# Decoder step: convolution and pooling mixer, output projection, routed experts

A Trainium2 kernel in raw Bass, and a series of changes to it. Each change is traced through the code, then its result is given.

The kernel projects 288 tokens into value, gate and pooling channels, convolves and normalises the gated values, sums the pooling channels over windows, and projects both through `wout`. It then routes every token to experts, whose gate, up and down matmuls run in pairs, and an overflow loop takes what exceeds an expert's 64 rows. The sync queue streams weights into `wsl`, `wgu` and `wdn`; the tensor engine multiplies into eight PSUM banks; the scalar, vector and Pool engines evacuate, combine and scatter. Many intermediate tensors are overlapping views of one `arena`. Ordering between engines is by hand-counted semaphores: a producer increments one on completion, and each consumer waits for the exact count that its block, group or expert needs.

## The inputs

The reference program's inputs, by name, type and shape:

~~~text
x_prompt: float32 [1, 256, 2048]
x_sample: float32 [8, 4, 2048]
state_conv: float32 [1, 8, 30, 1024]
state_pool: float32 [1, 8, 15, 1024]
g_mix: float32 [1, 2048]
w_in: float32 [1, 2048, 3072]
w_dw: float32 [1, 31, 1024]
b_dw: float32 [1, 1024]
ln_g: float32 [1, 1024]
ln_b: float32 [1, 1024]
w_pool: float32 [1, 4, 256, 256]
pool_scale: float32 [1, 1024]
w_out: float32 [1, 2048, 2048]
g_ffn: float32 [1, 2048]
w_rg: float32 [1, 2048, 4]
b_rg: float32 [1, 4]
w_re: float32 [1, 2048, 32]
b_re: float32 [1, 32]
w_gate: float32 [1, 32, 2048, 512]
w_up: float32 [1, 32, 2048, 512]
w_down: float32 [1, 32, 512, 2048]
g_final: float32 [2048]
~~~

## The kernel

This version passes the check below. Parts that the changes do not touch are left out, as marked.

~~~python
import concourse.bass as bass
from concourse import mybir
from contextlib import ExitStack
F32 = mybir.dt.float32
I32 = mybir.dt.int32
ALU = mybir.AluOpType
ACT = mybir.ActivationFunctionType
AXX = mybir.AxisListType.X
P = 128
D = 2048
KT = D // P
SEQ, NSEQ, SLEN = 256, 8, 4
NS = NSEQ * SLEN
NTOK = SEQ + NS
TS = (128, 128, 32)
T0 = (0, 128, 256)
TT = len(TS)
LANDING = (2, 0, 1)
assert sum(TS) == NTOK and T0[2] == SEQ and TS[2] == NS
QC = D // 4
CT = 8
DC = CT * P
W, HC = 31, 30
PERC = 2 * W + 4
HP = 15
AEXT = HC + NTOK
ULINE = HP + SEQ + NSEQ * (HP + SLEN)
SM0 = HP + SEQ
NE, NG, EG = 32, 4, 8
FE = 512
NR = NG + NE
EPS = 1e-6
BIG = 1e30
BLK = 64
CAP = 64
OVP = (2 * NTOK // CAP + 1) // 2
PAIRS = NE // 2
NBLK = 2 * (PAIRS + OVP)
PAD = 4096
AWAKE_START = (7, 4, 2)
AWAKE_SCALE = 8
HISTB = (4, 6, 7, 5, 4, 6)
AWAKE_ROUTE = (4, 2)
ROWB = (2, 3, 4, 0, 1)
SELB = (0, 1, 7, 0)
PARTB = ((0, 1, 6, 7), (4, 5, 2, 3))
GU_WORDS = KT * 2 * FE
WD_WORDS = (FE // P) * D
O_HT = 0
O_UL = O_HT + KT * NTOK
O_HIST = O_UL + CT * ULINE
O_ST = O_HIST + CT * NSEQ * HC
O_PROW = O_ST + CT * NTOK
O_AW = O_PROW + DC
O_HW = O_AW + 2 * AEXT
O_ACC = O_HW + 2 * NSEQ * (HC + SLEN)
O_VW = O_ACC + 2 * NTOK
O_SG = O_VW + 2 * NTOK
assert O_SG + 2 * NTOK <= GU_WORDS and CT * NTOK <= GU_WORDS - O_AW
O_MIX = GU_WORDS
O_WDR = O_MIX + CT * NTOK
O_WS = O_HIST
assert 4 * ULINE <= CT * NSEQ * HC
O_YC = O_MIX + KT * NTOK
O_AK = O_YC + CT * NTOK
AK = HC + NS
UK = HP + NS
O_UK = O_AK + CT * AK
# ... lines 69 to 71 left out
WSLOT = KT * 2 * P
class Chain:
    def __init__(self, engine, sem):
        self.engine, self.sem, self.base, self.n = engine, sem, 0, 0
    def step(self, ins):
        ins.then_inc(self.sem, 1)
        self.n += 1
    def link(self, ins):
        self.step(ins)
        self.engine.wait_ge(self.sem, self.base + self.n)
    def loop(self, i, per):
        self.start, self.per = self.base + self.n, per
        self.base, self.n = self.start + i * per, 0
    def end(self, times):
        assert self.n == self.per, (self.n, self.per)
        self.base, self.n = self.start + times * self.per, 0
def hybrid_decoder_step(nc, x_prompt, x_sample, state_conv, state_pool, g_mix, w_in, w_dw, b_dw, ln_g, ln_b,
# ... lines 89 to 91 left out
    with ctx:
        def sb(name, shape, dt=F32):
            return ctx.enter_context(nc.sbuf_tensor(name, shape, dt))
        def sem(name):
            return ctx.enter_context(nc.semaphore(name))
        yexp_dram = nc.dram_tensor("expert_rows", [NTOK * 4, D // 2], F32).ap()
# ... lines 98 to 173 left out
        ps = [ctx.enter_context(nc.psum_tensor(f"bank{b}", [P, 512], F32)) for b in range(8)]
        def words(t, off, n, parts=P):
            return t[0:parts, off:off + n]
        def dyn(t, off, n, parts=P):
            return t[0:parts, bass.DynSlice(off, n)]
        nmean, lnv, lnr, lnt = (words(lns, a * NTOK, NTOK) for a in range(4))
        ylast = words(lns, 0, D // 2)
        hT = words(arena, O_HT, KT * NTOK).rearrange("p (k t) -> p k t", k=KT)
        uline = words(arena, O_UL, CT * ULINE).rearrange("p (j t) -> p j t", j=CT)
        crow = words(arena, O_ST, 2 * DC, 120).rearrange("p (a c) -> p a c", a=2)
        prow = words(arena, O_PROW, DC, 120)
        prod = words(arena, O_ST, 2 * NS * W).rearrange("p (c t w) -> p c t w", c=2, t=NS)
        sT = words(arena, O_ST, CT * NTOK).rearrange("p (j t) -> p j t", j=CT)
        aw = words(arena, O_AW, 2 * AEXT).rearrange("p (c t) -> p c t", c=2)
        hw = words(arena, O_HW, 2 * NSEQ * (HC + SLEN)).rearrange("p (c s t) -> p c s t", c=2, s=NSEQ)
        acc = words(arena, O_ACC, 2 * NTOK).rearrange("p (c t) -> p c t", c=2)
        vw = words(arena, O_VW, 2 * NTOK).rearrange("p (c t) -> p c t", c=2)
        sg = words(arena, O_SG, 2 * NTOK).rearrange("p (c t) -> p c t", c=2)
# ... lines 192 to 233 left out
        wr_in = sem("wr_in")
        bias_in = sem("bias_in")
        gfin_in = sem("gfin_in")
        half_in = sem("half_in")
        slot_in = [sem(f"slot_in{a}") for a in range(2)]
        first_in = sem("first_in")
        gu_in = [sem(f"gu_in{c}") for c in range(2)]
        wd_in = [[sem(f"wd_in{s}{h}") for h in range(2)] for s in range(2)]
        st_out = sem("st_out")
        old_out = sem("old_out")
        y_out = [sem(f"y_out{s}") for s in range(2)]
        fin_out = sem("fin_out")
        prod_ready = sem("prod_ready")
# ... lines 247 to 354 left out
        COL = 2 * P
        @block.sync
        def _(sp):
# ... lines 358 to 360 left out
            sp.dma_start(wsl[0][:, 0:KT // 2, :], win[:, 0:KT // 2, 0:COL]).then_inc(half_in, 16)
            sp.dma_start(wsl[0][:, KT // 2:KT, :], win[:, KT // 2:KT, 0:COL]).then_inc(slot_in[0], 16)
            sp.dma_start(wsl[1], win[:, :, DC:DC + COL]).then_inc(slot_in[1], 16)
            with sp.Fori(1, 4) as g:
                for a in range(2):
                    sp.wait_ge(vg_mm, 4 * g + 2 * a - 2)
                    sp.dma_start(wsl[a], win[:, :, bass.DynSlice(g * COL + a * DC, COL)]).then_inc(slot_in[a], 16)
            for c in range(4):
                sp.wait_ge(vg_mm if c < 2 else u_mm, 14 + 2 * c if c < 2 else 2 * c - 2)
                sp.dma_start(wsl[c % 2], win[:, :, 2 * DC + (3 - c) * COL:2 * DC + (4 - c) * COL]).then_inc(slot_in[c % 2], 16)
            sp.wait_ge(u_mm, 6)
            sp.dma_start(wsl[0][:, 0:CT, :], wpool).then_inc(slot_in[0], 16)
            def load_gu(e, c, g, s=0):
                k = 2 if s == 1 and c == 0 else 8 * c
                w = (wgate, wup)[g][:, bass.DynSlice(e, 1), k:8 * c + 8, :].rearrange("p o k f -> p (o k f)")
                sp.dma_start(wgu[:, c, g, k - 8 * c:8, :].rearrange("p k f -> p (k f)"), w).then_inc(gu_in[c], 16)
            def load_first(e):
                for g, src in ((0, wgate), (1, wup)):
                    w = src[:, bass.DynSlice(e, 1), 0:2, :].rearrange("p o k f -> p (o k f)")
                    sp.dma_start(wgu_first[:, g, :, :].rearrange("p k f -> p (k f)"), w).then_inc(first_in, 16)
            def load_wd_part(e, s, h, j):
                w = wdown[:, bass.DynSlice(e, 1), h, j, :].rearrange("p o d -> p (o d)")
                sp.dma_start(wdn[s][h][:, j * D:(j + 1) * D], w).then_inc(wd_in[s][h], 16)
            def load_wd(e, s, h):
                w = wdown[:, bass.DynSlice(e, 1), h, :, :].rearrange("p o j d -> p (o j d)")
                sp.dma_start(wdn[s][h], w).then_inc(wd_in[s][h], 16)
            for c in range(8):
                if c == 0:
                    sp.wait_ge(u_mm, CT)
                elif c == 1:
                    sp.wait_ge(wp_mm, CT)
                else:
                    sp.wait_ge(o_mm, 2 * c - 2)
                sp.dma_start(wsl[(c + 1) % 2], wout[:, :, c * COL:(c + 1) * COL]).then_inc(slot_in[(c + 1) % 2], 16)
                if c == 1:
                    sp.wait_ge(st_out, 16 * 4)
# ... lines 397 to 399 left out
                if c == 6:
                    sp.wait_ge(mix_ready, CT)
                    load_wd_part(0, 0, 1, 1)
            sp.wait_ge(o_mm, KT - 2)
            load_wd_part(1, 1, 1, 0)
            load_wd_part(1, 1, 1, 1)
            sp.wait_ge(o_mm, KT)
            load_first(1)
            for h, j in ((0, 0), (0, 1), (1, 0)):
                load_wd_part(0, 0, h, j)
            for j in range(2):
                sp.wait_ge(row_mm, 2 * TT * (j + 1))
                load_wd_part(1, 1, 0, j)
            def gate_up(e, n, s):
                for c in range(2):
                    sp.wait_ge(gu_used, 4 * n + 2 * c - 2)
                    for g in range(2):
                        load_gu(e, c, g, s)
            def first_gate_up(e, n):
                sp.wait_ge(gu_used, 4 * n - 7)
                load_first(e)
            def down(e, n, s):
                for h in range(2):
                    sp.wait_ge(wd_used, 4 * n + 2 * h - 6)
                    load_wd(e, s, h)
            def next_weights(e):
                gate_up(e, e, 1)
                down(e + 1, e + 1, 0)
                gate_up(e + 1, e + 1, 0)
                first_gate_up(e + 2, e + 2)
            with sp.Fori(0, PAIRS - 2) as i:
                next_weights(2 * i + 1)
                down(2 * i + 3, 2 * i + 3, 1)
            next_weights(NE - 3)
            gate_up(NE - 1, NE - 1, 1)
            down(NE - 1, NE - 1, 1)
            sp.wait_ge(over_ready, 1)
            n_over = sp.value_load(eid_i[0:1, 2 * OVP:2 * OVP + 1], min_val=0, max_val=2 * OVP)
            with sp.If(n_over > 0):
                with sp.Fori(0, OVP) as j:
                    for s in range(2):
# ... lines 441 to 445 left out
                    for s in range(2):
                        sp.wait_ge(y_out[s], 16 * (PAIRS + j) + 16 - 16 * s)
                        sp.sem_inc(scattered, 1)
            by_token = yexp_dram.rearrange("(t c) d -> t (c d)", c=4)
            for h in range(2):
                sp.wait_ge(wd_in[1][h], 16 * (PAIRS - 1) + 32)
            sp.wait_ge(zero_out, 16)
            for s in range(2):
                sp.wait_ge(y_out[s], 16 * (PAIRS - s))
            sp.wait_ge(gu_used, 4 * (NE - 1) + 2)
            for t in range(2):
                for c in range(2):
                    sp.dma_start(yg[:, t, c, :], by_token[T0[t]:T0[t] + P, c * D:(c + 1) * D]).then_inc(yg_in[t][c], 16)
            sp.wait_ge(gu_used, 4 * NE)
            for c in range(2):
                sp.dma_start(yq[:, c, :], by_token[SEQ:NTOK, c * D:(c + 1) * D].rearrange("t (q d) -> q t d", q=4)).then_inc(yq_in[c], 16)
            sp.wait_ge(yq_in[1], 16)
            sp.dma_start(gfin, g_final[None, :].to_broadcast([P, D])).then_inc(gfin_in, 16)
            sp.dma_start(gfq, g_final.rearrange("(q o d) -> q o d", q=4, o=1).to_broadcast([4, NS, QC])).then_inc(gfin_in, 16)
            sp.wait_ge(out_ready, 1)
            sp.dma_start(y_prompt[0, 0:P, :], yg[:, 0, 0, :]).then_inc(fin_out, 16)
# ... lines 467 to 474 left out
        def _(pe):
            def stay_awake(n, bank=1):
                for _ in range(n):
                    pe.matmul(ps[bank][:, 0:P], ones[:, :], ones[:, :], start=True, stop=True)
# ... lines 479 to 496 left out
            def taps_and_states():
# ... lines 498 to 510 left out
                for b in range(2):
# ... lines 512 to 515 left out
                    last.then_inc(hist_mm, 1)
            def dense(bank, a, cc, rhs, order=range(KT), late=None, each=None, between=None):
                for n, k in enumerate(order):
                    if each:
                        pe.wait_ge(each, k + 1)
                    if late and n == KT // 2:
                        pe.wait_ge(*late)
                    if between and n == KT // 2:
                        between()
                    last = pe.matmul(ps[bank][:, 0:NTOK], wsl[a][:, k, cc * P:(cc + 1) * P], rhs[:, k, :],
                                     start=(n == 0), stop=(n == KT - 1))
                return last
            pe.wait_ge(half_in, 16)
            for cc in range(2):
                dense(cc, 0, cc, hT, late=(slot_in[0], 16) if cc == 0 else None, each=hT_ready if cc == 0 else None).then_inc(vg_mm, 1)
            taps_and_states()
            pe.wait_ge(slot_in[1], 16)
            for cc in range(2):
                dense(2 + cc, 1, cc, hT).then_inc(vg_mm, 1)
            pe.wait_ge(v_evac, 2)
            with pe.Fori(1, 4) as g:
                for a in range(2):
                    pe.wait_ge(slot_in[a], 16 * g + 16)
                    if a:
                        pe.wait_ge(v_evac, 2 * g + 1)
                    for cc in range(2):
                        dense(2 * a + cc, a, cc, hT).then_inc(vg_mm, 1)
                pe.wait_ge(v_evac, 2 * g + 2)
            def channel_sum(bank, parts):
                for j in range(2):
                    last = pe.matmul(ps[bank][:, 0:NTOK], ones[:, :], parts[:, j, :], start=(j == 0), stop=(j == 1))
                return last
            def pool_inputs(m):
                c, r = m % 2, m // 2
                pe.wait_ge(slot_in[c], 16 * (5 + r))
                if r == 0:
                    pe.wait_ge(v_evac if c == 0 else g_evac, CT)
                else:
                    pe.wait_ge(u_evac[c], 2)
                for cc in range(2):
                    dense(2 * c + cc, c, cc, hT).then_inc(u_mm, 1)
            pool_inputs(0)
            pool_inputs(1)
            pool_inputs(2)
            pe.wait_ge(sum_ready, 1)
            channel_sum(4, sqw[:, 4:6, :]).then_inc(sum_mm, 1)
            pool_inputs(3)
            pe.wait_ge(sq_ready, 1)
            channel_sum(5, sqw[:, 0:2, :]).then_inc(sumsq_mm, 1)
            pe.wait_ge(keep_ready, CT // 2)
            pe.wait_ge(hist_ready, 6)
            for b in range(2):
                for j in range(4 * b, 4 * b + 4):
                    last = pe.transpose(ps[6 + b][0:AK, (j % 4) * P:(j % 4 + 1) * P], ak[:, j, :], ident[:, :])
                last.then_inc(st_mm, 1)
            pe.wait_ge(u_evac[0], 4)
            pe.wait_ge(u_evac[1], 4)
            for b in range(2):
                for j in range(4 * b, 4 * b + 4):
                    last = pe.transpose(ps[2 + b][0:UK, (j % 4) * P:(j % 4 + 1) * P], uk[:, j, :], ident[:, :])
                last.then_inc(st_mm, 1)
            pe.wait_ge(slot_in[0], 16 * 7)
            pe.wait_ge(nmean_ready, 1)
            pe.wait_ge(var_ready, 1)
            for i in range(CT):
                g, dd = NG - 1 - i // 2, i % 2
                pe.wait_ge(s_ready, 2 * (i // 2) + 2)
                if i >= 2:
                    pe.wait_ge(wp_ready, i - 1)
                for a in range(2):
                    last = pe.matmul(ps[4 + i % 2][:, 0:NTOK], wsl[0][:, 2 * g + a, dd * P:(dd + 1) * P], sT[:, 2 * g + a, :],
                                     start=(a == 0), stop=(a == 1))
                last.then_inc(wp_mm, 1)
            pe.wait_ge(wp_ready, CT)
            pooled_first = tuple(range(CT, KT)) + tuple(range(CT))
            def router(n):
                for j in range(2):
                    pe.wait_ge(x1_ready[j], n + 1)
                    last = pe.matmul(ps[5][BLK * j:BLK * j + NR, 0:NTOK], wr3[:, 2 * n + j, :], xTk[:, 2 * n + j, :],
                                     start=False, stop=(n == KT // 2 - 1))
                return last
            def square_sums(parts):
                for part in parts:
                    for t in range(TT):
                        pe.matmul(ps[7][0:TS[t], t:t + 1], part[:, T0[t]:T0[t] + TS[t]], ones[:, 0:1], start=False, stop=False)
            def first_squares():
                pe.matmul(ps[7][:, 0:TT], zero[:, :], ones[:, 0:TT], start=True, stop=False)
                pe.wait_ge(sq_added, KT // 2 - 1)
                pe.wait_ge(x1_squared, KT // 2)
                square_sums((sq_sum[:, 0, :], sq_sum[:, 1, :], sq_pair[1][:, 0, :]))
            def token_rows(i):
                o, t = i // TT, i % TT
                if i >= len(ROWB):
                    pe.wait_ge(row_evac, i - len(ROWB) + 1)
                for q in range(4):
                    last = pe.transpose(ps[ROWB[i % len(ROWB)]][0:TS[t], q * P:(q + 1) * P],
                                        xTk[:, 4 * o + q, T0[t]:T0[t] + TS[t]], ident[:, :])
                last.then_inc(row_mm, 1)
            for n in range(KT):
                a = 1 - n % 4 // 2
                if n % 2 == 0:
                    pe.wait_ge(slot_in[a], 16 * (n // 4) + (16 * 7 if a else 16 * 8))
                if n >= 2:
                    pe.wait_ge(x1_ready[n % 2], n // 2)
                if n == 0:
                    dense(0, a, 0, mixT, order=pooled_first, late=(mix_ready, CT)).then_inc(o_mm, 1)
                    pe.wait_ge(st_ready, 4)
                    pe.wait_ge(wrs_ready, 1)
                    pe.matmul(ps[5][:, 0:NTOK], zero[:, :], mixT[:, 0, :], start=True, stop=False)
                else:
                    dense(n % 2, a, n % 2, mixT, between=first_squares if n == KT - 1 else None).then_inc(o_mm, 1)
                if n >= 2 and n % 2 == 0:
                    router(n // 2 - 1)
            token_rows(0)
            router(KT // 2 - 1).then_inc(router_mm, 1)
            pe.wait_ge(x1_squared, KT // 2 + 1)
            square_sums((sq_pair[1][:, 1, :],))
            pe.matmul(ps[7][:, 0:TT], zero[:, :], ones[:, 0:TT], start=False, stop=True).then_inc(norm_mm, 1)
            token_rows(1)
            token_rows(2)
# ... lines 636 to 658 left out
            def select(m, b):
                if b == 0:
                    pe.wait_ge(hot_ready, m + 1)
                if b == 3:
                    pe.wait_ge(xgT_ready, 4 * m + 1)
                for k in range(4 * b, 4 * b + 4):
                    for t in range(TT):
                        last = pe.matmul(ps[SELB[b]][:, (k % 4) * P:(k % 4 + 1) * P], x1r[:, t, k * P:(k + 1) * P], hot[:, t, :],
                                         start=(t == 0), stop=(t == TT - 1))
                last.then_inc(xgT_mm, 1)
            def pair(i, first=False, ahead=True, last=False):
                for s in range(2):
                    n = 2 * i + s
                    for c in range(4):
                        if first and s == 0:
                            for b in ((0, 1), (), (2, 3), ())[c]:
                                select(0, b)
                        if s == 0:
                            pe.wait_ge(xgT_ready, 4 * i + c + 1)
                        if c % 2 == 0:
                            pe.wait_ge(gu_in[c // 2], 32 * n + 32)
                        if s == 1 and c == 0:
                            pe.wait_ge(first_in, 32 * i + 32)
                        for k in range(4 * c, 4 * c + 4):
                            w = wgu_first[:, :, k, :] if s == 1 and k < 2 else wgu[:, k // 8, :, k % 8, :]
                            for h in range(2):
                                mm = pe.matmul(ps[4 + s][BLK * h:BLK * (h + 1), :], xgT[:, k, BLK * s:BLK * (s + 1)],
                                                 w[:, :, 256 * h:256 * (h + 1)], start=(k == 0), stop=(k == KT - 1))
                        mm.then_inc(gu_used, 1)
                    if first and s == 1:
                        pe.wait_ge(dst_ready, 2)
                    if ahead:
                        for b in ((0,), (1, 2, 3))[s] if first else (2 * s, 2 * s + 1):
                            select(i + 1, b)
                    if last and s == 0:
                        pe.wait_ge(last_ready, 1)
                        for t in range(TT):
                            ins = pe.transpose(ps[7][:, T0[t]:T0[t] + TS[t]], last_hot[0][0:TS[t], t, :], ident[0:TS[t], 0:TS[t]])
                        ins.then_inc(last_mm, 1)
                    pe.wait_ge(a_ready, n + 1)
                    for j in range(2):
                        mm = pe.transpose(ps[6][:, j * P:(j + 1) * P], a_sb[:, j * P:(j + 1) * P], ident[:, :])
                    mm.then_inc(at_mm, 1)
                    pe.wait_ge(aT_ready, n + 1)
                    def down(q, m):
                        half, j = q // 2, q % 2
                        for h in range(2):
                            mm = pe.matmul(ps[2 + m][BLK * h:BLK * (h + 1), :],
                                           aT[:, j * P + BLK * half:j * P + BLK * (half + 1)],
                                           wdn[s][half][:, j * D + 1024 * h + 512 * m:j * D + 1024 * h + 512 * (m + 1)],
                                           start=(q == 0), stop=(q == 3))
                        return mm
                    if last and s == 1:
                        for m in range(2):
                            for q in range(4):
# ... lines 714 to 716 left out
                                if m == 1:
                                    mm.then_inc(wd_used, 1)
                                elif q == 3:
                                    mm.then_inc(last_down, 1)
                    else:
                        for q in range(4):
                            if q % 2 == 0:
                                pe.wait_ge(wd_in[s][q // 2], 16 * i + 32)
                            down(q, 0)
                            down(q, 1).then_inc(wd_used, 1)
                    if first and s == 0:
                        pe.wait_ge(oh_ready, 1)
                        for c in range(2 * TT):
                            pe.matmul(ps[7][:, 0:NBLK], ohw[0:TS[c % TT], c, :], ohb[0:TS[c % TT], c, :], start=(c == 0), stop=(c == 2 * TT - 1))
                        for c in range(2 * TT):
                            mm = pe.matmul(ps[7][:, BLK:BLK + NBLK], ohw[0:TS[c % TT], c, :], ohg[0:TS[c % TT], c, :], start=(c == 0), stop=(c == 2 * TT - 1))
                        mm.then_inc(tab_mm, 1)
            pair(0, first=True)
            with pe.Fori(1, PAIRS - 1) as i:
                pair(i)
            pe.wait_ge(over_ready, 1)
            n_over = pe.value_load(eid_i[0:1, 2 * OVP:2 * OVP + 1], min_val=0, max_val=2 * OVP)
            pair(PAIRS - 1, ahead=False, last=True)
            with pe.If(n_over > 0):
                with pe.Fori(0, OVP) as j:
                    for b in range(4):
                        select(PAIRS + j, b)
                    pair(PAIRS + j, ahead=False)
            pe.wait_ge(lastT_ready, 1)
            for t in range(2):
                if t == 1:
                    pe.wait_ge(act_over, 1)
                    pe.wait_ge(first_sum, 1)
                    pe.wait_ge(yg_in[1][1], 16)
                for m in range(2):
# ... lines 752 to 755 left out
                    for h in range(2):
                        pe.matmul(ps[PARTB[t][2 * m + h]][:, :], lastT[BLK * h:BLK * (h + 1), T0[t]:T0[t] + P],
                                  ylast[BLK * h:BLK * (h + 1), 512 * m:512 * (m + 1)], start=(t == 0), stop=True).then_inc(part_mm, 1)
            pe.wait_ge(yq_in[1], 16)
            pe.wait_ge(part_added, 1)
# ... lines 761 to 766 left out
            pe.wait_ge(part_added, 2)
            pe.matmul(ps[1][:, 0:TT], same_token[:, :], ssb[:, :], start=True, stop=True).then_inc(total_mm, 1)
        @block.scalar
        def _(act):
# ... lines 771 to 780 left out
            act.wait_ge(act_in, 1)
            act.activation(sq[:, :], va[:, :], ACT.Sqrt).then_inc(sqrt_done, 1)
            act.wait_ge(pvT_mm, 1)
            act.copy(pvT[:, :], ps[7][:, 0:64]).then_inc(pvT_ready, 1)
            def values(g):
                for cc in range(2):
                    act.wait_ge(vg_mm, 4 * g + cc + 1)
                    act.copy(vw[:, cc, :], ps[cc][:, 0:NTOK]).then_inc(v_evac, 1)
            def gates(g):
                for cc in range(2):
                    act.wait_ge(vg_mm, 4 * g + cc + 3)
                    act.activation(sg[:, cc, :], ps[2 + cc][:, 0:NTOK], ACT.Sigmoid).then_inc(g_evac, 1)
                act.wait_ge(glu_ready, 2 * g + 2)
            values(0)
            act.wait_ge(wdT_mm, 1)
            act.copy(wdT3[:, :, 0:W], ps[5][:, 0:256].rearrange("p (j w) -> p j w", j=CT)[:, :, 0:W]).then_inc(wdT_ready, 1)
            act.wait_ge(pvT_ready, 1)
            act.copy(wdT3[:, :, W:32].rearrange("p j o -> p (j o)"), pbd).then_inc(wdT_ready, 1)
            for b in range(4):
                act.wait_ge(hist_mm, b + 1)
# ... lines 801 to 808 left out
            with act.Fori(1, 4) as g:
                values(g)
                gates(g)
            def pool_line(n):
                c, j = n % 4, CT - 2 - 2 * (n // 2) + n % 2
                act.wait_ge(u_mm, n + 1)
                act.copy(uline[:, j, HP:SM0], ps[c][:, 0:SEQ])
                act.copy(uk[:, j, :], ps[c][:, SEQ - HP:NTOK])
                act.copy(uline[:, j, SM0:ULINE].rearrange("p (s t) -> p s t", s=NSEQ)[:, :, HP:HP + SLEN],
                         ps[c][:, SEQ:NTOK].rearrange("p (s t) -> p s t", s=NSEQ)).then_inc(u_evac[c // 2], 1)
            for n in range(6):
                pool_line(n)
            act.wait_ge(sum_mm, 1)
            act.activation(nmean[:, :], ps[4][:, 0:NTOK], ACT.Copy, scale=-1.0 / DC).then_inc(nmean_ready, 1)
            act.wait_ge(centred, 1)
            act.activation(words(arena, O_AW, CT * NTOK), words(arena, O_YC, CT * NTOK), ACT.Square).then_inc(squared, 1)
            pool_line(6)
            pool_line(7)
            act.wait_ge(var_ready, 1)
            act.activation(lnr[:, :], lnv[:, :], ACT.Sqrt).then_inc(sqrt_done, 1)
            for i in range(CT):
                act.wait_ge(wp_mm, i + 1)
                j = CT - 2 - 2 * (i // 2) + i % 2
                act.activation(mixT[:, CT + j, :], ps[4 + i % 2][:, 0:NTOK], ACT.Copy, scale=pps[:, j:j + 1]).then_inc(wp_ready, 1)
            act.activation(silu_table[:, :], ones[:, 0:1], ACT.Silu)
            act.wait_ge(yn_ready, 1)
            for j in range(CT):
                act.activation(mixT[:, j, :], yc[:, j, :], ACT.Silu, bias=plb[:, j:j + 1], scale=plg[:, j:j + 1]).then_inc(mix_ready, 1)
            for n, (b, r) in enumerate(((6, AK), (7, AK), (2, UK), (3, UK))):
                act.wait_ge(st_mm, n + 1)
                act.copy(strow[0:r, n // 2, (n % 2) * 512:(n % 2 + 1) * 512], ps[b][0:r, :]).then_inc(st_ready, 1)
            act.wait_ge(st_ready, 4)
            act.dma_start(conv_p[0, 0], strow[0:HC, 0, :]).then_inc(st_out, 16)
            act.dma_start(conv_s[0, :, HC - SLEN:HC, :], strow[HC:AK, 0, :]).then_inc(st_out, 16)
# ... lines 843 to 845 left out
            def token_square(n, j0, j1):
                for j in range(j0, j1):
                    act.wait_ge(x1_ready[j], n + 1)
                if n >= 2:
                    act.wait_ge(sq_added, n - 1)
                act.activation(sq_pair[n % 2][:, j0:j1, :], xTk[:, 2 * n + j0:2 * n + j1, :], ACT.Square).then_inc(x1_squared, 1)
            def token_rows(i):
                o, t = i // TT, i % TT
                act.wait_ge(row_mm, i + 1)
                act.copy(x1p[0:TS[t], t, 32 * o:32 * o + 32, :],
                         ps[ROWB[i % len(ROWB)]][0:TS[t], :].rearrange("r (p k) -> r p k", k=KT)).then_inc(row_evac, 1)
# ... lines 857 to 861 left out
            act.wait_ge(act_in, 2)
            act.activation(sq[:, :], va[:, :], ACT.Sqrt).then_inc(sqrt_done, 1)
            for i in range(1, 4 * TT):
                token_rows(i)
# ... lines 866 to 870 left out
            for q in range(4):
                act.copy(x1q[NS * q:NS * (q + 1), :].rearrange("r (p k) -> r p k", k=KT), x1p[0:NS, 2, 32 * q:32 * (q + 1), :]).then_inc(x1q_ready, 1)
            def pair(i, first=False, last=False):
                for s in range(2):
                    n = 2 * i + s
                    if not (last and s == 1):
                        act.wait_ge(ysb_free[s], i + 1)
                    act.wait_ge(gu_used, 4 * n + 4)
                    act.activation(sl_sb[:, :], ps[4 + s][:, 0:256], ACT.Silu).then_inc(sl_ready, 1)
                    act.wait_ge(at_mm, n + 1)
                    act.copy(aT[:, :], ps[6][:, 0:256]).then_inc(aT_ready, 1)
                    if first and s == 0:
                        act.wait_ge(dst_ready, 2)
                    if last and s == 1:
                        act.wait_ge(zero_out, 16)
                        act.wait_ge(last_down, 1)
                        act.activation(ylast[:, 0:512], ps[2][:, :], ACT.Copy, scale=dyn(wslot, n, 1)).then_inc(y0_ready, 1)
                        act.wait_ge(wd_used, 4 * n + 4)
                        act.activation(ylast[:, 512:1024], ps[3][:, :], ACT.Copy, scale=dyn(wslot, n, 1)).then_inc(y1_ready, 1)
                    else:
                        act.wait_ge(wd_used, 4 * n + 4)
                        act.activation(ysb[:, s, 0:512], ps[2][:, :], ACT.Copy, scale=dyn(wslot, n, 1)).then_inc(y0_ready, 1)
            pair(0, first=True)
            with act.Fori(1, PAIRS - 1) as i:
# ... lines 895 to 903 left out
            def root(n, a, b):
                act.wait_ge(act_in, 5 + n)
                act.activation(sq[:, a:b], va[:, a:b], ACT.Sqrt).then_inc(sqrt_done, 1)
# ... lines 907 to 920 left out
            def rsqrt(v, root, r, tmp, n):
                dve.wait_ge(sqrt_done, n)
                link(dve.reciprocal(r, root))
                link(dve.tensor_tensor(tmp, r, r, ALU.mult))
                link(dve.scalar_tensor_tensor(out=tmp, in0=tmp, scalar=-0.5, in1=v, op0=ALU.mult, op1=ALU.mult))
                link(dve.scalar_tensor_tensor(out=r, in0=tmp, scalar=1.5, in1=r, op0=ALU.add, op1=ALU.mult))
# ... lines 927 to 995 left out
            def add_squares(n):
                dve.wait_ge(x1_squared, n + 1)
                if n == 1:
                    dve.tensor_tensor(sq_sum, sq_pair[0], sq_pair[1], ALU.add).then_inc(sq_added, 2)
                else:
                    dve.wait_ge(sq_added, n)
                    dve.tensor_tensor(sq_sum, sq_sum, sq_pair[n % 2], ALU.add).then_inc(sq_added, 1)
# ... lines 1003 to 1020 left out
            def over(a, n):
                return a.to_broadcast([P, TT, n])
# ... lines 1023 to 1028 left out
            def first(onehot, values, top, tmp, n, iota, mark=ALU.is_equal):
                link(dve.tensor_tensor(tmp, values, over(top, n), ALU.is_equal))
                link(dve.scalar_tensor_tensor(out=tmp, in0=tmp, scalar=-64.0, in1=iota, op0=ALU.mult, op1=ALU.add))
                link(dve.tensor_reduce(ix[:, :, :], tmp, AXX, ALU.min))
                link(dve.scalar_tensor_tensor(out=onehot, in0=iota, scalar=-64.0, in1=over(ix[:, :, :], n), op0=ALU.add, op1=mark))
# ... lines 1034 to 1059 left out
            def inputs(m, b):
                dve.wait_ge(xgT_mm, 4 * m + b + 1)
                dve.tensor_tensor(xgT[:, 4 * b:4 * b + 4, :], ps[SELB[b]][:, :].rearrange("p (k s) -> p k s", k=4),
                                  gfp[:, 4 * b:4 * b + 4, None].to_broadcast([P, 4, P]), ALU.mult).then_inc(xgT_ready, 1)
# ... lines 1064 to 1066 left out
            def take(v):
                ch.step(dve.tensor_tensor(rc[:, :, :], v, oh1[:, :, :], ALU.mult))
                link(dve.tensor_tensor(rc2[:, :, :], v, oh2[:, :, :], ALU.mult))
                ch.step(dve.tensor_reduce(slot[:, 0, :], rc[:, :, :], AXX, ALU.add))
                link(dve.tensor_reduce(slot[:, 1, :], rc2[:, :, :], AXX, ALU.add))
# ... lines 1072 to 1138 left out
            def add_part(t):
                dve.wait_ge(first_sum, t + 1)
                for m in range(2):
                    for h in range(2):
                        n = 4 * t + 2 * m + h
                        seg = yg[:, t, 0, 1024 * h + 512 * m:1024 * h + 512 * (m + 1)]
                        dve.wait_ge(part_mm, n + 1)
                        dve.tensor_tensor(seg, seg, ps[PARTB[t][2 * m + h]][:, :], ALU.add).then_inc(part_added, 1)
            def mean_square(t):
                dve.wait_ge(act_chain, 2 * t + 2)
                link(dve.tensor_tensor(va[:, t:t + 1], ss[:, t:t + 1], ssp[:, t:t + 1], ALU.add))
                return dve.tensor_scalar(va[:, t:t + 1], va[:, t:t + 1], 1.0 / D, EPS, ALU.mult, ALU.add)
            def inverse_root(n, a, b):
                dve.wait_ge(act_in, 5 + n)
                rsqrt(va[:, a:b], sq[:, a:b], rs[:, a:b], tn[:, a:b], 4 + n)
            def gain(t, d0, d1):
                dve.scalar_tensor_tensor(out=yg[:, t, 0, d0:d1], in0=yg[:, t, 0, d0:d1], scalar=rs[:, t:t + 1], in1=gfin[:, d0:d1],
                                         op0=ALU.mult, op1=ALU.mult).then_inc(out_ready, 1)
# ... lines 1157 to 1164 left out
            def pair(i, first=False, ahead=True, last=False):
                for s in range(2):
                    n = 2 * i + s
                    if last and s == 0:
                        last_one_hot()
                    dve.wait_ge(sl_ready, n + 1)
                    dve.tensor_tensor(a_sb[:, :].rearrange("p (j f) -> p f j", j=2), sl_sb[:, :].rearrange("p (f j) -> p f j", j=2),
                                      ps[4 + s][:, 256:512].rearrange("p (f j) -> p f j", j=2), ALU.mult).then_inc(a_ready, 1)
                    if first and s == 0:
                        results_table()
                        dve.wait_ge(dst_ready, 2)
                    if ahead and s == 1:
                        for b in range(4):
                            inputs(i + 1, b)
                        one_hot(i + 2)
                    if last and s == 0:
                        dve.wait_ge(last_mm, 1)
                        ch.step(dve.tensor_copy(lastT, ps[7][:, 0:NTOK]))
                        for h in range(2):
                            for m in range(2):
                                q = 2 * h + m
                                ch.step(dve.tensor_copy(lastP[BLK * h:BLK * (h + 1), m, NS * q:NS * (q + 1)], ps[7][BLK * h:BLK * (h + 1), SEQ:NTOK]))
                        dve.wait_ge(dve_chain, ch.n)
                        dve.sem_inc(lastT_ready, 1)
                    if not (last and s == 1):
                        dve.wait_ge(wd_used, 4 * n + 4)
                        dve.tensor_scalar(ysb[:, s, 512:1024], ps[3][:, :], dyn(wslot, n, 1), None, ALU.mult).then_inc(y1_ready, 1)
# ... lines 1192 to 1234 left out
        def _(pool):
# ... lines 1236 to 1242 left out
            link(pool.memset(lg[:, :, :], 0.0))
            pool.memset(ones[:, :], 1.0).then_inc(const_ready, 1)
            link(pool.memset(aw[:, :, 0:HC], 0.0))
            link(pool.memset(uline[:, :, 0:HP], 0.0))
# ... lines 1247 to 1261 left out
            pool.sem_inc(const_ready, 1)
            pool.wait_ge(slot_in[0], 16)
            pool.dma_start(wdr, w_dw[0]).then_inc(wdr_in, 16)
            srow = state_conv[0].rearrange("s t c -> (s t) c")
            for a in range(2):
                pool.dma_start(crow[:, a, :], srow[120 * a:120 * (a + 1), :]).then_inc(st_in, 16)
            pool.dma_start(prow, state_pool[0].rearrange("s t c -> (s t) c")).then_inc(st_in, 16)
            pool.wait_ge(slot_in[1], 16)
            pool.dma_start(wr3[:, :, 0:NG], w_rg[0].rearrange("(k p) c -> p k c", p=P)).then_inc(wr_in, 16)
            pool.dma_start(wr3[:, :, NG:NR], w_re[0].rearrange("(k p) c -> p k c", p=P)).then_inc(wr_in, 16)
            pool.dma_start(bias[:, 0:NG], b_rg[0:1, :].to_broadcast([P, NG])).then_inc(bias_in, 16)
            pool.dma_start(bias[:, NG:NR], b_re[0:1, :].to_broadcast([P, NE])).then_inc(bias_in, 16)
            pool.dma_start(gfp[:, :], g_ffn[0].rearrange("(p k) -> p k", p=P)).then_inc(gfp_in, 16)
            pool.dma_start(conv_s[0, :, 0:HC - SLEN, :], state_conv[0, :, SLEN:HC, :]).then_inc(old_out, 16)
            pool.dma_start(pool_s[0, :, 0:HP - SLEN, :], state_pool[0, :, SLEN:HP, :]).then_inc(old_out, 16)
            pool.wait_ge(wdT_ready, 2)
            pool.wait_ge(hist_ready, 4)
            with pool.Fori(0, 4) as g:
                ch.loop(g, 1)
                pool.tensor_copy(wdw[:, :, :], dyn(wdT, 64 * g, 64).rearrange("p (c w) -> p c w", c=2))
                pool.tensor_copy(hw[:, :, :, 0:HC], dyn(arena, O_HIST + 2 * NSEQ * HC * g, 2 * NSEQ * HC)
                                 .rearrange("p (c s t) -> p c s t", c=2, s=NSEQ)).then_inc(work_ready, 1)
                pool.wait_ge(glu_ready, 2 * g + 2)
                pool.sem_inc(waited, 1)
                link(pool.tensor_copy(hw[:, :, :, HC:HC + SLEN], aw[:, :, HC + SEQ:AEXT].rearrange("p c (s t) -> p c s t", s=NSEQ)))
                for cc in range(2):
                    first_taps = hw[:, cc, :, 0:SLEN]
                    windows = bass.AP(first_taps.tensor, first_taps.offset, [first_taps.ap[0], [HC + SLEN, NSEQ], [1, SLEN], [1, W]])
                    taps = wdw[:, cc, 0:W][:, None, None, :].to_broadcast([P, NSEQ, SLEN, W])
                    pool.tensor_tensor(prod[:, cc, :, :].rearrange("p (s t) w -> p s t w", s=NSEQ), windows, taps,
                                       ALU.mult).then_inc(prod_ready, 1)
                pool.tensor_copy(dyn(arena, O_AK + 2 * AK * g, 2 * AK).rearrange("p (c t) -> p c t", c=2),
                                 aw[:, :, AEXT - AK:AEXT]).then_inc(keep_ready, 1)
                pool.wait_ge(conv_chain, PERC * (g + 1))
            ch.end(4)
            for m in range(NG):
                g = NG - 1 - m
                pool.wait_ge(u_evac[m % 2], 2 * (m // 2) + 2)
                x = uline[:, 2 * g:2 * g + 2, :]
                src, n = x, 1
                for step in range(g + 1):
# ... lines 1303 to 1314 left out
                pool.wait_ge(s_ready, 2 * m + 2)
            pool.wait_ge(yn_ready, 1)
            pool.memset(ylast, 0.0).then_inc(zero_ready, 1)
            def scatter_rows(rows, at, done):
                pool.indirect_dma_start(out=yexp_dram, out_offset=bass.IndirectOffsetOnAxis(ap=at, axis=0),
                                        in_=rows, in_offset=None, bounds_check=4 * NTOK - 1, oob_is_err=False).then_inc(done, 16)
            def scatter(i, last=False, over=False):
                for s in range(2):
                    n = 2 * i + s
# ... lines 1324 to 1327 left out
                    if not (isinstance(i, int) and i == 0):
                        pool.wait_ge(y_out[s], 16 * i - 16 * (s if over else 0))
                    pool.sem_inc(ysb_free[s], 1)
                    if isinstance(i, int) and i == 0:
# ... lines 1332 to 1351 left out
_INS = ["x_prompt", "x_sample", "state_conv", "state_pool", "g_mix", "w_in", "w_dw", "b_dw", "ln_g", "ln_b", "w_pool",
        "pool_scale", "w_out", "g_ffn", "w_rg", "b_rg", "w_re", "b_re", "w_gate", "w_up", "w_down", "g_final"]
_OUTS = [(1, SEQ, D), (NSEQ, SLEN, D), (1, 1, HC, DC), (1, NSEQ, HC, DC), (1, 1, HP, DC), (1, NSEQ, HP, DC)]
def kernel(**inputs):
# ... lines 1356 to 1361 left out
    for name in _INS:
        a = _np.ascontiguousarray(inputs[name])
        arrays[f"in_{name}_dram"] = a
        args.append(nc.dram_tensor(f"in_{name}_dram", a.shape, _mybir.dt.from_np(a.dtype), kind="ExternalInput").ap())
    for i, shape in enumerate(_OUTS):
        args.append(nc.dram_tensor(f"out_{i}_dram", shape, _mybir.dt.float32, kind="ExternalOutput").ap())
# ... lines 1368 to 1371 left out
~~~

## The check

Each version is built for the chip and then run in the instruction-level simulator with its race detector on. The run must end, and the outputs must be finite and agree with the reference within bounds. A version can fail by a data race (a PSUM bank conflict among them), a semaphore race, a deadlock, NaN or inf, wrong values, a read of memory that it has not written, or a refusal by the build. The simulator fills memory that was never written with NaN and refuses most reads of bytes that still belong to an earlier tile.

## Change 1, to the kernel above

~~~diff
--- before.py
+++ after.py
@@ -415,6 +415,12 @@
                     sp.wait_ge(gu_used, 4 * n + 2 * c - 2)
                     for g in range(2):
                         load_gu(e, c, g, s)
+            def gate_up_quarters(e, n, s):
+                for c, k0, k1 in ((0, 2 * s, 4), (0, 4, 8), (1, 8, 12), (1, 12, 16)):
+                    sp.wait_ge(gu_used, 4 * n - 4 + k1 // 4)
+                    for g in range(2):
+                        w = (wgate, wup)[g][:, e:e + 1, k0:k1, :].rearrange("p o k f -> p (o k f)")
+                        sp.dma_start(wgu[:, c, g, k0 - 8 * c:k1 - 8 * c, :].rearrange("p k f -> p (k f)"), w).then_inc(gu_in[c], 16)
             def first_gate_up(e, n):
                 sp.wait_ge(gu_used, 4 * n - 7)
                 load_first(e)
@@ -430,8 +436,11 @@
             with sp.Fori(0, PAIRS - 2) as i:
                 next_weights(2 * i + 1)
                 down(2 * i + 3, 2 * i + 3, 1)
-            next_weights(NE - 3)
-            gate_up(NE - 1, NE - 1, 1)
+            gate_up(NE - 3, NE - 3, 1)
+            down(NE - 2, NE - 2, 0)
+            gate_up_quarters(NE - 2, NE - 2, 0)
+            first_gate_up(NE - 1, NE - 1)
+            gate_up_quarters(NE - 1, NE - 1, 1)
             down(NE - 1, NE - 1, 1)
             sp.wait_ge(over_ready, 1)
             n_over = sp.value_load(eid_i[0:1, 2 * OVP:2 * OVP + 1], min_val=0, max_val=2 * OVP)
@@ -666,7 +675,14 @@
                         last = pe.matmul(ps[SELB[b]][:, (k % 4) * P:(k % 4 + 1) * P], x1r[:, t, k * P:(k + 1) * P], hot[:, t, :],
                                          start=(t == 0), stop=(t == TT - 1))
                 last.then_inc(xgT_mm, 1)
-            def pair(i, first=False, ahead=True, last=False):
+            def rows_by_gate_up(s, k0, k1):
+                for k in range(k0, k1):
+                    w = wgu_first[:, :, k, :] if s == 1 and k < 2 else wgu[:, k // 8, :, k % 8, :]
+                    for h in range(2):
+                        mm = pe.matmul(ps[4 + s][BLK * h:BLK * (h + 1), :], xgT[:, k, BLK * s:BLK * (s + 1)],
+                                       w[:, :, 256 * h:256 * (h + 1)], start=(k == 0), stop=(k == KT - 1))
+                return mm
+            def pair(i, first=False, ahead=True, last=False, over=False):
                 for s in range(2):
                     n = 2 * i + s
                     for c in range(4):
@@ -675,16 +691,13 @@
                                 select(0, b)
                         if s == 0:
                             pe.wait_ge(xgT_ready, 4 * i + c + 1)
-                        if c % 2 == 0:
-                            pe.wait_ge(gu_in[c // 2], 32 * n + 32)
-                        if s == 1 and c == 0:
+                        if last:
+                            pe.wait_ge(gu_in[c // 2], 32 * (NE - 2) + 64 * s + 32 * (c % 2 + 1))
+                        elif c % 2 == 0:
+                            pe.wait_ge(gu_in[c // 2], 32 * n + (96 if over else 32))
+                        if s == 1 and c == 0 and not last:
                             pe.wait_ge(first_in, 32 * i + 32)
-                        for k in range(4 * c, 4 * c + 4):
-                            w = wgu_first[:, :, k, :] if s == 1 and k < 2 else wgu[:, k // 8, :, k % 8, :]
-                            for h in range(2):
-                                mm = pe.matmul(ps[4 + s][BLK * h:BLK * (h + 1), :], xgT[:, k, BLK * s:BLK * (s + 1)],
-                                                 w[:, :, 256 * h:256 * (h + 1)], start=(k == 0), stop=(k == KT - 1))
-                        mm.then_inc(gu_used, 1)
+                        rows_by_gate_up(s, 2 if last and s == 1 and c == 0 else 4 * c, 4 * c + 4).then_inc(gu_used, 1)
                     if first and s == 1:
                         pe.wait_ge(dst_ready, 2)
                     if ahead:
@@ -695,6 +708,8 @@
                         for t in range(TT):
                             ins = pe.transpose(ps[7][:, T0[t]:T0[t] + TS[t]], last_hot[0][0:TS[t], t, :], ident[0:TS[t], 0:TS[t]])
                         ins.then_inc(last_mm, 1)
+                        pe.wait_ge(first_in, 32 * i + 32)
+                        rows_by_gate_up(1, 0, 2)
                     pe.wait_ge(a_ready, n + 1)
                     for j in range(2):
                         mm = pe.transpose(ps[6][:, j * P:(j + 1) * P], a_sb[:, j * P:(j + 1) * P], ident[:, :])
@@ -741,7 +756,7 @@
                 with pe.Fori(0, OVP) as j:
                     for b in range(4):
                         select(PAIRS + j, b)
-                    pair(PAIRS + j, ahead=False)
+                    pair(PAIRS + j, ahead=False, over=True)
             pe.wait_ge(lastT_ready, 1)
             for t in range(2):
                 if t == 1:
~~~

The last pair's gate and up weights are loaded in quarters counted on `gu_in`, the second expert's first two row blocks are multiplied early, and the overflow thresholds are shifted. Two things are to be checked: whether each `gu_in` wait in the last pair proves that the quarter about to be read has fully landed, and whether `ps[5]` accumulates all sixteen row blocks exactly once from a free bank.

`gate_up_quarters` posts both quarters of a half on one semaphore. `gu_in[0]` stands at 30 * 32 = 960 after experts 0 to 29; expert 30's row blocks 0 to 3 bring it to 992 with two DMAs, and blocks 4 to 7 to 1024 with two more. The loads are gated by `4 * n - 4 + k1 // 4`, which is 117 and 118 for n = 30, and expert 29's own matmuls raise `gu_used` from 116 to 120. All four DMAs can be in flight before expert 30 has consumed anything.

The tensor engine waits for 32 * 30 + 32 = 992. The Trainium skill's DMA page says that a DMA's 16 arrives as single increments from engines that finish independently. Increments of the second quarter can therefore fill the count while first-quarter bytes are missing.

`ps[5]` gets blocks 0 and 1 early, starting at k = 0, then 2 to 15, each once. Its earlier contents were released by `a_ready` 30, awaited in the previous pair. That place holds; the wait for 992 is a semaphore race.

Verdict: it fails with a semaphore race.

Result: the version failed with a semaphore race.

~~~text
SemaphoreRace: PE (I-1777) waits for semaphore $114 gu_in0 >= 992, which can be met by SP (I-227) (incremented it to 976), SP (I-228) (incremented it to 992) and also by SP (I-230) (incremented it to 1008), SP (I-231) (incremented it to 1024): on hardware the wait may pass after either.
~~~

## Change 2, to the kernel above

~~~diff
--- before.py
+++ after.py
@@ -618,7 +618,6 @@
                 if n >= 2:
                     pe.wait_ge(x1_ready[n % 2], n // 2)
                 if n == 0:
-                    dense(0, a, 0, mixT, order=pooled_first, late=(mix_ready, CT)).then_inc(o_mm, 1)
                     pe.wait_ge(st_ready, 4)
                     pe.wait_ge(wrs_ready, 1)
                     pe.matmul(ps[5][:, 0:NTOK], zero[:, :], mixT[:, 0, :], start=True, stop=False)
~~~

The change removes the tensor engine's `dense` call for output block 0, with its `late` wait on `mix_ready` and its increment of `o_mm`. Two things are to be checked: whether `o_mm` reaches every count that its waiters name, and whether `ps[0]` holds the complete product for block 0 when that block is read.

The block loop raises `o_mm` once for each block, and `KT` is 16. With the call for n = 0 gone, only the `else` branch posts, for n = 1 to 15, so the count ends at 15 and block n brings it to n instead of n + 1. While the tensor engine is inside block 15, at the waits of `first_squares`, the count is 14.

The sync queue waits for 2 to 12 inside its `wout` loop, then for `KT - 2` = 14, then for `KT` = 16. Even with all fifteen blocks finished, 16 is never reached. Behind that wait stands `load_first(1)`, whose weights `pair(0, first=True)` needs. The circle closes earlier, inside block 15. There `first_squares` waits for `sq_added` 7 and `x1_squared` 8, and the eighth takes in block 14's squares, for which the scalar engine needs `x1_ready[0]` at 8. That follows the evacuation of block 14 from `ps[0]`. The evacuation's own wait is among the lines left out, but the count that marked block 14 in the kernel above is 15, and 15 is now posted only when block 15 ends. The tensor engine waits for the evacuation and the evacuation waits for the tensor engine: a deadlock.

`ps[0]` is a second fault. Its last writer before block 2 is now `pool_inputs(2)`, so it holds an input projection where block 0's product belongs. Outputs are compared only after a run ends, so the deadlock is met first.

Verdict: it deadlocks.

Result: the version deadlocked.

~~~text
DeadlockException: Deadlock detected!
simulate(): machine quiescent with 7 timeline(s) still parked — deadlock:
  Core 0: DVE waits for PE, PE waits for DVE.
  The program has branches, so an instruction said to be still to come may never run.
  Core 0: DVE is stuck at I-2944 (TensorTensor, kernel.py:1004): o_mm (Sem162) is 14 and must be >= 15. PE I-1199 (Matmult, kernel.py:525) would add 1, but comes 17 instructions after I-1182, where PE is stuck.
  Core 0: PE is stuck at I-1182 (EventSemaphore, just before kernel.py:600): sq_added (Sem191) is 6 and must be >= 7. DVE I-2947 (TensorTensor, kernel.py:1001) would add 1, but comes 2 instructions after I-2944, where DVE is stuck.
[cut]
~~~

## Change 3, to the kernel above

~~~diff
--- before.py
+++ after.py
@@ -237,6 +237,7 @@
         half_in = sem("half_in")
         slot_in = [sem(f"slot_in{a}") for a in range(2)]
         first_in = sem("first_in")
+        quarter_in = [sem(f"quarter_in{c}") for c in range(4)]
         gu_in = [sem(f"gu_in{c}") for c in range(2)]
         wd_in = [[sem(f"wd_in{s}{h}") for h in range(2)] for s in range(2)]
         st_out = sem("st_out")
@@ -415,6 +416,12 @@
                     sp.wait_ge(gu_used, 4 * n + 2 * c - 2)
                     for g in range(2):
                         load_gu(e, c, g, s)
+            def gate_up_quarters(e, n, s):
+                for c, k0, k1 in ((0, 2 * s, 4), (0, 4, 8), (1, 8, 12), (1, 12, 16)):
+                    sp.wait_ge(gu_used, 4 * n - 4 + k1 // 4)
+                    for g in range(2):
+                        w = (wgate, wup)[g][:, e:e + 1, k0:k1, :].rearrange("p o k f -> p (o k f)")
+                        sp.dma_start(wgu[:, c, g, k0 - 8 * c:k1 - 8 * c, :].rearrange("p k f -> p (k f)"), w).then_inc(gu_in[c], 16)
             def first_gate_up(e, n):
                 sp.wait_ge(gu_used, 4 * n - 7)
                 load_first(e)
@@ -430,8 +437,11 @@
             with sp.Fori(0, PAIRS - 2) as i:
                 next_weights(2 * i + 1)
                 down(2 * i + 3, 2 * i + 3, 1)
-            next_weights(NE - 3)
-            gate_up(NE - 1, NE - 1, 1)
+            gate_up(NE - 3, NE - 3, 1)
+            down(NE - 2, NE - 2, 0)
+            gate_up_quarters(NE - 2, NE - 2, 0)
+            first_gate_up(NE - 1, NE - 1)
+            gate_up_quarters(NE - 1, NE - 1, 1)
             down(NE - 1, NE - 1, 1)
             sp.wait_ge(over_ready, 1)
             n_over = sp.value_load(eid_i[0:1, 2 * OVP:2 * OVP + 1], min_val=0, max_val=2 * OVP)
@@ -666,7 +676,14 @@
                         last = pe.matmul(ps[SELB[b]][:, (k % 4) * P:(k % 4 + 1) * P], x1r[:, t, k * P:(k + 1) * P], hot[:, t, :],
                                          start=(t == 0), stop=(t == TT - 1))
                 last.then_inc(xgT_mm, 1)
-            def pair(i, first=False, ahead=True, last=False):
+            def rows_by_gate_up(s, k0, k1):
+                for k in range(k0, k1):
+                    w = wgu_first[:, :, k, :] if s == 1 and k < 2 else wgu[:, k // 8, :, k % 8, :]
+                    for h in range(2):
+                        mm = pe.matmul(ps[4 + s][BLK * h:BLK * (h + 1), :], xgT[:, k, BLK * s:BLK * (s + 1)],
+                                       w[:, :, 256 * h:256 * (h + 1)], start=(k == 0), stop=(k == KT - 1))
+                return mm
+            def pair(i, first=False, ahead=True, last=False, over=False):
                 for s in range(2):
                     n = 2 * i + s
                     for c in range(4):
@@ -675,16 +692,13 @@
                                 select(0, b)
                         if s == 0:
                             pe.wait_ge(xgT_ready, 4 * i + c + 1)
-                        if c % 2 == 0:
-                            pe.wait_ge(gu_in[c // 2], 32 * n + 32)
-                        if s == 1 and c == 0:
+                        if last:
+                            pe.wait_ge(quarter_in[c], 32 * s + 32)
+                        elif c % 2 == 0:
+                            pe.wait_ge(gu_in[c // 2], 32 * n + (-32 if over else 32))
+                        if s == 1 and c == 0 and not last:
                             pe.wait_ge(first_in, 32 * i + 32)
-                        for k in range(4 * c, 4 * c + 4):
-                            w = wgu_first[:, :, k, :] if s == 1 and k < 2 else wgu[:, k // 8, :, k % 8, :]
-                            for h in range(2):
-                                mm = pe.matmul(ps[4 + s][BLK * h:BLK * (h + 1), :], xgT[:, k, BLK * s:BLK * (s + 1)],
-                                                 w[:, :, 256 * h:256 * (h + 1)], start=(k == 0), stop=(k == KT - 1))
-                        mm.then_inc(gu_used, 1)
+                        rows_by_gate_up(s, 2 if last and s == 1 and c == 0 else 4 * c, 4 * c + 4).then_inc(gu_used, 1)
                     if first and s == 1:
                         pe.wait_ge(dst_ready, 2)
                     if ahead:
@@ -695,6 +709,8 @@
                         for t in range(TT):
                             ins = pe.transpose(ps[7][:, T0[t]:T0[t] + TS[t]], last_hot[0][0:TS[t], t, :], ident[0:TS[t], 0:TS[t]])
                         ins.then_inc(last_mm, 1)
+                        pe.wait_ge(first_in, 32 * i + 32)
+                        rows_by_gate_up(1, 0, 2)
                     pe.wait_ge(a_ready, n + 1)
                     for j in range(2):
                         mm = pe.transpose(ps[6][:, j * P:(j + 1) * P], a_sb[:, j * P:(j + 1) * P], ident[:, :])
@@ -741,7 +757,7 @@
                 with pe.Fori(0, OVP) as j:
                     for b in range(4):
                         select(PAIRS + j, b)
-                    pair(PAIRS + j, ahead=False)
+                    pair(PAIRS + j, ahead=False, over=True)
             pe.wait_ge(lastT_ready, 1)
             for t in range(2):
                 if t == 1:
~~~

The last pair's gate and up weights are loaded in quarters, its matmuls wait on new `quarter_in` semaphores, and the overflow pairs' `gu_in` threshold changes. Two things are to be checked: whether the loads in `gate_up_quarters` bring `quarter_in[c]` to the counts that `pair` awaits, and whether the overflow threshold on `gu_in` equals the total posted once that pair's weights have landed.

`quarter_in` is a new list of four semaphores, and `pair` waits for `quarter_in[c]` at `32 * s + 32`. The eight loads per expert in `gate_up_quarters` end in `.then_inc(gu_in[c], 16)`. They post on `gu_in`, so each `quarter_in[c]` remains 0.

The tensor engine enters `pair(PAIRS - 1, ...)` with n = 30 and stops at c = 0, needing 32. The sync queue's loads for expert 30 are gated by `gu_used` 117 to 120, which expert 29 supplies, and they land. For expert 31 the first gate is 4 * 31 - 4 + 1 = 121. Only expert 30's first matmul group raises `gu_used` from 120, and it lies behind the `quarter_in[0]` wait. The scalar engine needs 124 for the same expert. Nothing can move: a deadlock.

The overflow threshold is a second fault. The quarters bring each `gu_in[c]` to 960 + 64 + 64 = 1088, while n = 32 asks for 32 * 32 - 32 = 992, so that wait would pass before the overflow weights land. The overflow branch follows the last pair in program order, so it is not reached.

Verdict: it deadlocks.

Result: the version deadlocked.

~~~text
DeadlockException: Deadlock detected!
simulate(): machine quiescent with 48 timeline(s) still parked — deadlock:
  core 0 I-1777: parked on DeviceAcquire { device: Engine { engine: PE, component: WAIT_STAGE }, role: OTHER, parts: DeviceParts { mask: 65535, mode: 0 } }
  core 0 I-1777: parked on SemWait { wait: SyncWait { sync_type: semaphore, id: 114, ant_name: Some("quarter_in0"), wait_mode: sem_ge_imm, wait_value: Some(32), wait_reg: None }, receive_overhead_ns: 29 }
  core 0 I-1778: parked on DeviceAcquire { device: Engine { engine: PE, component: WAIT_STAGE }, role: OTHER, parts: DeviceParts { mask: 65535, mode: 0 } }
  core 0 I-1779: parked on DeviceAcquire { device: Engine { engine: PE, component: WAIT_STAGE }, role: OTHER, parts: DeviceParts { mask: 65535, mode: 0 } }
[cut]
~~~

## Change 4, to the kernel above

~~~diff
--- before.py
+++ after.py
@@ -182,7 +182,7 @@
         uline = words(arena, O_UL, CT * ULINE).rearrange("p (j t) -> p j t", j=CT)
         crow = words(arena, O_ST, 2 * DC, 120).rearrange("p (a c) -> p a c", a=2)
         prow = words(arena, O_PROW, DC, 120)
-        prod = words(arena, O_ST, 2 * NS * W).rearrange("p (c t w) -> p c t w", c=2, t=NS)
+        prod = ysb[:, :, :].rearrange("p s f -> p (s f)")[:, 0:2 * NS * W].rearrange("p (c t w) -> p c t w", c=2, t=NS)
         sT = words(arena, O_ST, CT * NTOK).rearrange("p (j t) -> p j t", j=CT)
         aw = words(arena, O_AW, 2 * AEXT).rearrange("p (c t) -> p c t", c=2)
         hw = words(arena, O_HW, 2 * NSEQ * (HC + SLEN)).rearrange("p (c s t) -> p c s t", c=2, s=NSEQ)
@@ -553,15 +553,15 @@
                 else:
                     pe.wait_ge(u_evac[c], 2)
                 for cc in range(2):
-                    dense(2 * c + cc, c, cc, hT).then_inc(u_mm, 1)
-            pool_inputs(0)
-            pool_inputs(1)
-            pool_inputs(2)
-            pe.wait_ge(sum_ready, 1)
-            channel_sum(4, sqw[:, 4:6, :]).then_inc(sum_mm, 1)
-            pool_inputs(3)
-            pe.wait_ge(sq_ready, 1)
-            channel_sum(5, sqw[:, 0:2, :]).then_inc(sumsq_mm, 1)
+                    if m == 3 and cc == 1:
+                        pe.wait_ge(sq_ready, 1)
+                        channel_sum(5, sqw[:, 0:2, :]).then_inc(sumsq_mm, 1)
+                    dense(2 * c + cc, c, cc, hT, between=sum_of_channels if m == 2 and cc == 1 else None).then_inc(u_mm, 1)
+            def sum_of_channels():
+                pe.wait_ge(sum_ready, 1)
+                channel_sum(4, sqw[:, 4:6, :]).then_inc(sum_mm, 1)
+            for m in range(4):
+                pool_inputs(m)
             pe.wait_ge(keep_ready, CT // 2)
             pe.wait_ge(hist_ready, 6)
             for b in range(2):
@@ -577,7 +577,7 @@
             pe.wait_ge(slot_in[0], 16 * 7)
             pe.wait_ge(nmean_ready, 1)
             pe.wait_ge(var_ready, 1)
-            for i in range(CT):
+            def pooled(i):
                 g, dd = NG - 1 - i // 2, i % 2
                 pe.wait_ge(s_ready, 2 * (i // 2) + 2)
                 if i >= 2:
@@ -586,8 +586,23 @@
                     last = pe.matmul(ps[4 + i % 2][:, 0:NTOK], wsl[0][:, 2 * g + a, dd * P:(dd + 1) * P], sT[:, 2 * g + a, :],
                                      start=(a == 0), stop=(a == 1))
                 last.then_inc(wp_mm, 1)
+            def out_half(cc, h):
+                for k in range(CT * h, CT * h + CT):
+                    if h == 0 and cc == 0:
+                        pe.wait_ge(mix_ready, k + 1)
+                    last = pe.matmul(ps[cc][:, 0:NTOK], wsl[1][:, k, cc * P:(cc + 1) * P], mixT[:, k, :],
+                                     start=(k == 0), stop=(k == KT - 1))
+                return last
+            for i in range(6):
+                pooled(i)
+            pe.wait_ge(slot_in[1], 16 * 7)
+            out_half(0, 0)
+            pooled(6)
+            pooled(7)
+            out_half(1, 0)
             pe.wait_ge(wp_ready, CT)
-            pooled_first = tuple(range(CT, KT)) + tuple(range(CT))
+            for cc in range(2):
+                out_half(cc, 1).then_inc(o_mm, 1)
             def router(n):
                 for j in range(2):
                     pe.wait_ge(x1_ready[j], n + 1)
@@ -618,11 +633,10 @@
                 if n >= 2:
                     pe.wait_ge(x1_ready[n % 2], n // 2)
                 if n == 0:
-                    dense(0, a, 0, mixT, order=pooled_first, late=(mix_ready, CT)).then_inc(o_mm, 1)
                     pe.wait_ge(st_ready, 4)
                     pe.wait_ge(wrs_ready, 1)
                     pe.matmul(ps[5][:, 0:NTOK], zero[:, :], mixT[:, 0, :], start=True, stop=False)
-                else:
+                elif n > 1:
                     dense(n % 2, a, n % 2, mixT, between=first_squares if n == KT - 1 else None).then_inc(o_mm, 1)
                 if n >= 2 and n % 2 == 0:
                     router(n // 2 - 1)
@@ -816,24 +830,32 @@
                 act.copy(uk[:, j, :], ps[c][:, SEQ - HP:NTOK])
                 act.copy(uline[:, j, SM0:ULINE].rearrange("p (s t) -> p s t", s=NSEQ)[:, :, HP:HP + SLEN],
                          ps[c][:, SEQ:NTOK].rearrange("p (s t) -> p s t", s=NSEQ)).then_inc(u_evac[c // 2], 1)
-            for n in range(6):
+            def pooled(i):
+                act.wait_ge(wp_mm, i + 1)
+                j = CT - 2 - 2 * (i // 2) + i % 2
+                act.activation(mixT[:, CT + j, :], ps[4 + i % 2][:, 0:NTOK], ACT.Copy, scale=pps[:, j:j + 1]).then_inc(wp_ready, 1)
+            def swish(j):
+                act.activation(mixT[:, j, :], yc[:, j, :], ACT.Silu, bias=plb[:, j:j + 1], scale=plg[:, j:j + 1]).then_inc(mix_ready, 1)
+            for n in range(5):
                 pool_line(n)
             act.wait_ge(sum_mm, 1)
             act.activation(nmean[:, :], ps[4][:, 0:NTOK], ACT.Copy, scale=-1.0 / DC).then_inc(nmean_ready, 1)
             act.wait_ge(centred, 1)
             act.activation(words(arena, O_AW, CT * NTOK), words(arena, O_YC, CT * NTOK), ACT.Square).then_inc(squared, 1)
+            pool_line(5)
+            act.activation(preload[:, :], ones[:, 0:1], ACT.Sqrt)
             pool_line(6)
-            pool_line(7)
             act.wait_ge(var_ready, 1)
             act.activation(lnr[:, :], lnv[:, :], ACT.Sqrt).then_inc(sqrt_done, 1)
+            act.activation(silu_table[:, :], ones[:, 0:1], ACT.Silu)
+            pool_line(7)
+            act.wait_ge(yn_ready, 1)
+            for j in range(4):
+                swish(j)
             for i in range(CT):
-                act.wait_ge(wp_mm, i + 1)
-                j = CT - 2 - 2 * (i // 2) + i % 2
-                act.activation(mixT[:, CT + j, :], ps[4 + i % 2][:, 0:NTOK], ACT.Copy, scale=pps[:, j:j + 1]).then_inc(wp_ready, 1)
-            act.activation(silu_table[:, :], ones[:, 0:1], ACT.Silu)
-            act.wait_ge(yn_ready, 1)
-            for j in range(CT):
-                act.activation(mixT[:, j, :], yc[:, j, :], ACT.Silu, bias=plb[:, j:j + 1], scale=plg[:, j:j + 1]).then_inc(mix_ready, 1)
+                pooled(i)
+                if i < 4:
+                    swish(4 + i)
             for n, (b, r) in enumerate(((6, AK), (7, AK), (2, UK), (3, UK))):
                 act.wait_ge(st_mm, n + 1)
                 act.copy(strow[0:r, n // 2, (n % 2) * 512:(n % 2 + 1) * 512], ps[b][0:r, :]).then_inc(st_ready, 1)
~~~

The change moves `prod` into `ysb`, splits the first two output blocks into `out_half` calls among the pooled matmuls, and reorders the scalar engine's `pool_line`, `pooled` and `swish` work. Two things are to be checked: whether every wait in the new tensor and scalar orders can be met without a cycle, and whether `prod` fits `ysb` and is dead before `ysb` receives expert rows.

On the scalar engine `pool_line(4)` needs only `u_mm` 5, after which it waits for `sum_mm`. The tensor engine posts that inside the matmuls that become `u_mm` 6. `pool_line(5)` and `pool_line(6)` need 6 and 7, and `sumsq_mm` is posted before 8, so `var_ready` does not stand behind `pool_line(7)`. Next, `pooled(0)` to `pooled(5)` give `wp_mm` 6 and need at most `wp_ready` 4. The eighth `mix_ready` follows the scalar `pooled(3)`, which needs `wp_mm` 4, so `out_half(0, 0)` ends and `pooled(6)` and `pooled(7)` get `wp_ready` 5 and 6. The late halves post `o_mm` 1 and 2; `elif n > 1` keeps both banks untouched until `x1_ready` releases them.

`prod` takes 2 * 32 * 31 = 1984 of `ysb`'s 2 * 1024 words. Pool waits for `conv_chain` at 4 * 66 = 264, the wait that also guards its rewriting of `prod`, before it posts `ysb_free`. The scalar engine awaits `ysb_free` before its half; the vector half needs `wd_used`, which follows `aT_ready`, posted after that wait.

Verdict: it passes the check.

Result: the version passed the check.

## Change 5, on top of change 4

~~~diff
--- before.py
+++ after.py
@@ -1298,8 +1298,9 @@
             pool.dma_start(pool_s[0, :, 0:HP - SLEN, :], state_pool[0, :, SLEN:HP, :]).then_inc(old_out, 16)
             pool.wait_ge(wdT_ready, 2)
             pool.wait_ge(hist_ready, 4)
-            with pool.Fori(0, 4) as g:
-                ch.loop(g, 1)
+            for g in range(4):
+                if g:
+                    pool.wait_ge(conv_chain, PERC * g)
                 pool.tensor_copy(wdw[:, :, :], dyn(wdT, 64 * g, 64).rearrange("p (c w) -> p c w", c=2))
                 pool.tensor_copy(hw[:, :, :, 0:HC], dyn(arena, O_HIST + 2 * NSEQ * HC * g, 2 * NSEQ * HC)
                                  .rearrange("p (c s t) -> p c s t", c=2, s=NSEQ)).then_inc(work_ready, 1)
@@ -1314,8 +1315,7 @@
                                        ALU.mult).then_inc(prod_ready, 1)
                 pool.tensor_copy(dyn(arena, O_AK + 2 * AK * g, 2 * AK).rearrange("p (c t) -> p c t", c=2),
                                  aw[:, :, AEXT - AK:AEXT]).then_inc(keep_ready, 1)
-                pool.wait_ge(conv_chain, PERC * (g + 1))
-            ch.end(4)
+            pool.wait_ge(work_ready, 4)
             for m in range(NG):
                 g = NG - 1 - m
                 pool.wait_ge(u_evac[m % 2], 2 * (m // 2) + 2)
~~~

The Pool engine's convolution loop is unrolled in Python, its `conv_chain` wait moves to the start of the next iteration, and a `work_ready` wait replaces the final one. Two things are to be checked: whether the pooling sums write only bytes that the last convolution group no longer needs, and whether the counts that `link` awaits stay right without `ch.loop` and `ch.end`.

`sT` takes 8 * 288 = 2304 words from `O_ST` and ends at `O_PROW`, 1024 words below `O_AW`, where `aw`, `hw`, `acc`, `vw` and `sg` begin. In the version it starts from, `prod` already lies in `ysb`. The working lines at `O_WS = O_HIST` need 4 * 423 = 1692 of the history's 1920 words. The loop reads that history in the copy into `hw`, which posts `work_ready`, so count 4 says the last copy is complete. Groups 1 to 3 still wait for `conv_chain` 66, 132 and 198 before rewriting `wdw`, `hw` or `prod`. Pool still awaits `yn_ready` before `ysb_free`, and a mean scaled by `-1.0 / DC` takes in every group's convolution, so `prod` is dead before `ysb` receives expert rows.

`ch.loop(g, 1)` set `base` to start + g and `n` to 0, so the one `link` per group awaited start + g + 1. Now `base` stays and `n` grows by one per group, which gives the same four counts. Afterwards `base + n` is start + 4, the sum that `ch.end(4)` left.

Verdict: it passes the check.

Result: the version passed the check.
